# Retention, convolution and attention transformer layers with expert-choice mixture of experts

A Trainium2 kernel in Tile, and a series of changes to it. Each change is traced through the code, then its result is given.

The kernel runs its stages one after another, holding activations in tagged SBUF slots `R0` to `R32` and `T0` upward and PSUM slots `B…` and `D…`, each tag with one slot. Weights stream in through `wunits`: a DMA loads a raw unit into the next place of `raw_ring`, and `split` has ScalarE and VectorE turn it into a high and a low half in a `W` slot for the three-product matmuls of `mm3`. Matmul results leave PSUM by ScalarE or VectorE, and intermediate rows pass through DRAM tensors such as `x3_d` and `hf_d`. The last stage picks 128 tokens for each of 16 experts, gathers their rows, runs the expert and scatter-adds the result, with the last expert added through a one-hot matmul. Semaphores generated from the data dependences order the engines, and a slot passes to the next tile of its tag only after every access to the present one.

## The inputs

The reference program's inputs, by name, type and shape:

~~~text
x: float32 [1, 1024, 1024]
mem: float32 [1, 256, 1024]
positions: int32 [1, 1024]
norm_mix_w: float32 [1024]
w_in: float32 [1024, 2560]
conv_w: float32 [31, 512]
conv_b: float32 [512]
conv_ln_w: float32 [512]
conv_ln_b: float32 [512]
ret_gn_w: float32 [512]
w_out: float32 [1024, 1024]
norm_xattn_w: float32 [1024]
norm_mem_w: float32 [1024]
xq_w: float32 [1024, 1024]
xkv_w: float32 [1024, 2048]
xo_w: float32 [1024, 1024]
norm_mlp_w: float32 [1024]
mlp_up_w: float32 [1024, 4096]
mlp_down_w: float32 [4096, 1024]
norm_f_w: float32 [1024]
c_2: float32 [1, 1024]
ctx_2: float32 [1, 256, 1024]
c_ctx_2: float32 [1024]
w_ada_2: float32 [1, 1024, 6144]
b_ada_2: float32 [1, 6144]
g_mix_2: float32 [1, 1024]
w_in_2: float32 [1, 1024, 2304]
conv_w_2: float32 [1, 3, 512]
sink_2: float32 [1, 8]
w_out_2: float32 [1, 1024, 1024]
g_ffn_2: float32 [1, 1024]
w_router_2: float32 [1, 1024, 16]
w_gate_2: float32 [1, 16, 1024, 1024]
w_up_2: float32 [1, 16, 1024, 1024]
w_down_2: float32 [1, 16, 1024, 1024]
g_final_2: float32 [1024]
~~~

## The kernel

This version passes the check below. Parts that the changes do not touch are left out, as marked.

~~~python
import math
from contextlib import ExitStack
import numpy as np
import concourse.bass as bass
import concourse.tile as tile
from concourse import mybir
from concourse._compat import with_exitstack
F32 = mybir.dt.float32
F32R = mybir.dt.float32r
BF = mybir.dt.bfloat16
I32 = mybir.dt.int32
U32 = mybir.dt.uint32
AF = mybir.ActivationFunctionType
OP = mybir.AluOpType
AX = mybir.AxisListType
EPS = 1e-6
MLP_CHUNKS = [2, 2] + [4] * 7
D = 1024
S = 1024
HALF = 512
NEG = -1.0e30
INV_FREQ = [1.0, 0.5623413324356079, 0.3162277638912201, 0.17782793939113617,
# ... lines 23 to 27 left out
def tile_kernel(ctx: ExitStack, tc: tile.TileContext, d, out, stop=None, dbg=None):
    nc = tc.nc
    pe, act, dve, pool = nc.tensor, nc.scalar, nc.vector, nc.gpsimd
    cst = ctx.enter_context(tc.tile_pool(name="cst", bufs=1))
    sb = ctx.enter_context(tc.tile_pool(name="sb", bufs=1))
    psum = ExitStack()
    ps = [psum.enter_context(tc.tile_pool(name="psA", bufs=1, space=bass.MemoryType.PSUM))]
    def new_psum(name):
        psum.close()
        ps[0] = psum.enter_context(tc.tile_pool(name=name, bufs=1, space=bass.MemoryType.PSUM))
    ctx.callback(psum.close)
    dr = ctx.enter_context(tc.tile_pool(name="dr", bufs=1, space=bass.MemoryType.DRAM))
    cnt = [0]
    def nm(s):
        cnt[0] += 1
        return f"{s}_{cnt[0]}"
    def R(i, shape, dt=F32, name="r"):
        return sb.tile(shape, dt, tag=f"R{i}", bufs=1, name=nm(name))
    def T(i, shape, dt=F32, name="t"):
        return sb.tile(shape, dt, tag=f"T{i}", bufs=1, name=nm(name))
    def B(i, name="b"):
        return ps[0].tile([128, 512], F32, tag=f"B{i}", bufs=1, name=nm(name))
    class Ring:
        def __init__(self, items):
            self.items, self.n = list(items), 0
        def __call__(self):
            self.n += 1
            return self.items[(self.n - 1) % len(self.items)]
    tn = {}
    def tiny(shape, role=None, ring=32):
        n = tn.get(role, 0)
        tn[role] = n + 1
        return sb.tile(shape, F32, tag=f"y{role or ''}{n % ring}", bufs=1, name=nm("y"))
    ident = cst.tile([128, 128], F32, name="ident")
    with tc.high_priority(offset=4500):
        nc.sync.dma_start(ident, d["ident"])
    small = cst.tile([128, 216], F32, name="small")
    with tc.high_priority(offset=4000):
        nc.sync.dma_start(small, d["small"])
    kc = cst.tile([128, 40], F32, name="kc")
    nc.sync.dma_start(kc, d["kconst"])
    convw = small[:, 0:124].rearrange("p (c w) -> p c w", c=4)
    convb = small[:, 124:128]
    convw2 = small[:, 128:140].rearrange("p (c w) -> p c w", c=4)
    cvec = small[:, 140:156]
    g_in, g_x, g_mlp, g_mem, g_mix, g_ffn = (small[:, 156 + 8 * i:164 + 8 * i] for i in range(6))
# ... lines 74 to 79 left out
    def bcast(t, src, n):
        nc.sync.dma_start(t, bass.AP(tensor=src.tensor, offset=src.offset, ap=[[0, 128], [1, n]]))
        return t
    def bc(i, src, n=1024):
        return bcast(R(i, [128, n], name="bc"), src, n)
    def split(hi, lo, src):
        act.activation(hi, src, AF.Copy)
        dve.tensor_sub(lo, src, hi.bitcast(F32))
    raw_ring = [Ring([("raw", i) for i in range(3)])]
    w_ring = [Ring(range(5))]
    def raw_unit(src):
        pre, i = raw_ring[0]()
        raw = sb.tile([128, 1024], F32, tag=f"{pre}{i}", bufs=1, name=nm("raw"))
        nc.sync.dma_start(raw, src)
        return raw
    def wunits(src, i0, n, ahead=1500):
        res = []
        with tc.high_priority(offset=ahead):
            for u in range(i0, i0 + n):
                raw = raw_unit(src[u])
                w = sb.tile([128, 2, 1024], F32R, tag=f"W{w_ring[0]()}", bufs=1, name=nm("w"))
                split(w[:, 0, :], w[:, 1, :], raw)
                res.append(w)
        return res
    def mm3(out_, l, r, first, last):
        pe.matmul(out_, l[0], r[0], start=first, stop=False)
        pe.matmul(out_, l[0], r[1], start=False, stop=False)
        pe.matmul(out_, l[1], r[0], start=False, stop=last)
    def tm_part(p, lhs, units, k0, first, last):
        n = 2 * len(units)
        for k in range(n):
            w = units[k // 2]
            o = (k % 2) * 512
            mm3(p, lhs(k0 + k), (w[:, 0, o:o + 512], w[:, 1, o:o + 512]), first and k == 0, last and k == n - 1)
    def tm_block(p, lhs, units):
        tm_part(p, lhs, units, 0, True, True)
    def fm_block(p, unit, rhs, n=512):
        for k in range(8):
            mm3(p[:, :n], (unit[:, 0, k * 128:(k + 1) * 128], unit[:, 1, k * 128:(k + 1) * 128]),
                rhs(k), k == 0, k == 7)
    def rsqrt_of(ss, scale, n=1, eps=EPS):
        v = tiny([128, n])
        dve.tensor_scalar(v, ss, scale, eps, op0=OP.mult, op1=OP.add)
        s = tiny([128, n])
        act.activation(s, v, AF.Sqrt)
        r = tiny([128, n])
        dve.reciprocal(r, s)
        a = tiny([128, n])
        dve.tensor_mul(a, r, r)
        dve.tensor_mul(a, a, v)
        dve.tensor_scalar(a, a, -0.5, 1.5, op0=OP.mult, op1=OP.add)
        r2 = tiny([128, n])
        dve.tensor_mul(r2, r, a)
        return r2
    junk = cst.tile([128, 1024], BF, name="junk")
    def sumsq(x):
        ss = tiny([128, 1])
        act.activation(junk, x, AF.Square, accum_out=ss)
        return ss
    def row_rstd(x):
        return rsqrt_of(sumsq(x), 1.0 / D)
    def unit_rows(x):
        dve.tensor_scalar(x, x, row_rstd(x), None, op0=OP.mult)
        return x
    def scaled(dst, x, r, gain):
        dve.scalar_tensor_tensor(dst, x, r, gain, op0=OP.mult, op1=OP.mult)
        return dst
    tmod = Ring([4, 5, 7])
    def evac_split(hi, lo, p, gain=None, shift=None):
        if gain is None:
            act.activation(hi, p, AF.Copy)
            dve.tensor_sub(lo, p, hi.bitcast(F32))
        elif shift is None:
            act.activation(hi, p, AF.Copy, scale=gain)
            dve.scalar_tensor_tensor(lo, p, gain, hi.bitcast(F32), op0=OP.mult, op1=OP.subtract)
        else:
            n = p.shape[-1]
            f = T(tmod(), [128, n], name="mod")
            act.activation(f, p, AF.Identity, scale=gain, bias=shift)
            dve.tensor_copy(hi, f)
            dve.tensor_sub(lo, f, hi.bitcast(F32))
    def col(c, k):
        return None if c is None else c[:, k:k + 1]
    def to_fm(xs, regs, banks, name="hT", gain=None, shift=None):
        res = []
        for k, reg in enumerate(regs):
            p = B(banks(), "ptT")
            for j, x in enumerate(xs):
                pe.transpose(p[:, j * 128:(j + 1) * 128], x[:, k * 128:(k + 1) * 128], ident)
            h = R(reg, [128, 2, 512], F32R, name=name)
            evac_split(h[:, 0, :], h[:, 1, :], p, col(gain, k), col(shift, k))
            res.append(h)
        return res
    def fm_pairs(xs, regs, banks, gain, shift=None):
        res = []
        for kp in range(4):
# ... lines 176 to 187 left out
        return res
    def pair_rhs(hP, sl):
        def f(k):
            h = hP[k // 2]
            return (h[:, k % 2, 0, sl], h[:, k % 2, 1, sl])
        return f
    def fm_one(x, regs, banks, parts=(0, 1), res=None, gain=None, shift=None):
        res = {} if res is None else res
        for kp in parts:
            p = B(banks(), "pt1")
            for kk in range(4):
                k = 4 * kp + kk
                pe.transpose(p[:, kk * 128:(kk + 1) * 128], x[:, k * 128:(k + 1) * 128], ident)
            h = R(regs[kp], [128, 2, 512], F32R, name="x1T")
            if gain is None:
                evac_split(h[:, 0, :], h[:, 1, :], p)
            else:
                f = T(tmod(), [128, 512], name="mod")
                for kk in range(4):
                    k, cs_ = 4 * kp + kk, rows(kk)
                    act.activation(f[:, cs_], p[:, cs_], AF.Identity, scale=col(gain, k), bias=col(shift, k))
                dve.tensor_copy(h[:, 0, :], f)
                dve.tensor_sub(h[:, 1, :], f, h[:, 0, :].bitcast(F32))
            res[kp] = h
        def f(k):
            h = res[k // 4]
            o = (k % 4) * 128
            return (h[:, 0, o:o + 128], h[:, 1, o:o + 128])
        return f, res
    def tile_of(hT, t):
        half, j = divmod(t, 4)
        def f(k):
            h = hT[half][k]
            return (h[:, 0, j * 128:(j + 1) * 128], h[:, 1, j * 128:(j + 1) * 128])
        return f
    def half_of(hT, half):
        def f(k):
            h = hT[half][k]
            return (h[:, 0, :], h[:, 1, :])
        return f
    def rows(t, n=1):
        return slice(t * 128, (t + n) * 128)
    def dbg_store(name, ap, src):
        if dbg is not None and name in dbg:
            nc.gpsimd.dma_start(dbg[name][ap], src)
    def load(t, src):
        nc.sync.dma_start(t, src)
        return t
    def store(dst, t):
        nc.sync.dma_start(dst, t)
    def dram(shape, name, dt=F32):
        return dr.tile(shape, dt, name=name)
    H = {0: list(range(0, 8)), 1: list(range(8, 16))}
# ... lines 241 to 251 left out
    pos_i = cst.tile([128, 8], I32, name="pos_i")
    load(pos_i, d["positions"])
    posf = cst.tile([128, 8], F32, name="posf")
# ... lines 255 to 259 left out
    TWO_PI = 2 * math.pi
# ... lines 261 to 263 left out
    MAGIC = 12582912.0
    def turns(k, a, unit):
        dve.tensor_scalar(k, a, 1.0 / (TWO_PI * unit), MAGIC, op0=OP.mult, op1=OP.add)
        dve.tensor_scalar(k, k, MAGIC, unit, op0=OP.subtract, op1=OP.mult)
    def less(a, k, c):
        dve.scalar_tensor_tensor(a, k, -c, a, op0=OP.mult, op1=OP.add)
# ... lines 270 to 316 left out
    for t in range(8):
# ... lines 318 to 322 left out
        A = T(4 + 2 * (t % 2), [128, 512], name="rotA")
# ... lines 324 to 328 left out
        A = A.rearrange("p (g h f) -> p g h f", g=16, h=2)
# ... lines 330 to 336 left out
    def v_tile(t):
        p = B(pv_ring(), "v")
        tm_block(p, tile_of(hT, t), uv)
        r2 = T(tr2(), [128, 512], name="vt")
        act.activation(r2, p, AF.Copy)
        store(v_d[t], r2)
    M = load(R(21, [128, 8, 128], name="M"), d["decay"].rearrange("p (h i) -> p h i", h=8))
# ... lines 344 to 347 left out
    def retention(t):
# ... lines 349 to 352 left out
        qr = load(R(4 + t % 2, [128, 2, 512], name="qr"), qr_d[t])
        qkt, rg = qr[:, 0, :], qr[:, 1, :]
        vt = load(T(t % 2, [128, 512], name="vl"), v_d[t])
        p = B(2, "qkT")
        for b in range(4):
            pe.transpose(p[:, b * 128:(b + 1) * 128], qkt[:, b * 128:(b + 1) * 128], ident)
        qkT = qkTs[0][:, t % 2, :]
        act.activation(qkT, p, AF.Copy)
        for hh in range(4):
            hs = slice(32 * hh, 32 * hh + 32)
            act.activation(qbd[hs, :, hh, :], p[hs, 0:256].rearrange("p (b i) -> p b i", b=2), AF.Copy)
        PT = []
        for b in range(2):
            p = B(3 + b, "sc")
            pe.matmul(p, qkT[:, (2 + b) * 128:(3 + b) * 128], qbd[:, b].rearrange("p h i -> p (h i)"), start=True, stop=True)
            pf = T(2 + b, [128, 512], name="pf")
# ... lines 369 to 371 left out
        for b in range(2):
            p = B(3 + b, "yin")
            for q in range(2):
                ps_ = slice(q * 256, (q + 1) * 256)
                pe.matmul(p[:, ps_], vt[:, rows(2 * b + q)], PT[b][:, ps_], start=True, stop=True)
            pv = p.rearrange("p (q h i) -> p q h i", q=2, h=2)
            for r in range(2):
                act.activation(yF[64 * r:64 * r + 64, 2 * b:2 * b + 2, :], pv[64 * r:64 * r + 64, :, r, :], AF.Copy)
        p = B(2, "yT")
        for q in range(4):
            pe.transpose(p[:, q * 128:(q + 1) * 128], yF[:, q, :], ident)
        yt = T(5, [128, 8, 64], name="yt")
        p3 = p.rearrange("p (h e) -> p h e", h=8)
        if t > 0:
# ... lines 386 to 390 left out
            dve.tensor_mul(yx, px.rearrange("p (h e) -> p h e", h=8), xi[:, :, None].to_broadcast([128, 8, 64]))
            dve.tensor_add(yt, p3, yx)
        else:
            dve.tensor_copy(yt, p3)
        if t < 7:
            kz = T(6, [128, 8, 32], name="kz")
# ... lines 397 to 400 left out
            for b in range(2):
                vs = slice(b * 256, (b + 1) * 256)
                pe.matmul(p[:, vs], kzf[:, rows(b)], vt[:, vs], start=True, stop=True)
            p4 = p.rearrange("p (b h e) -> p b h e", b=2, h=4)
            for hh in range(4):
                hs = slice(32 * hh, 32 * hh + 32)
                act.activation(kvm[hs, :, hh, :], p4[hs, :, hh, :], AF.Copy)
            if t == 0:
                dve.tensor_copy(St, kvm.rearrange("p b h e -> p (b h e)"))
            else:
                for b in range(2):
                    vs = slice(b * 256, (b + 1) * 256)
                    dve.scalar_tensor_tensor(St[:, vs], St[:, vs], g128[:, b:b + 1], kvm[:, b].rearrange("p h e -> p (h e)"),
                                             op0=OP.mult, op1=OP.add)
        st = tiny([128, 8, 6], "bst", 1)
        with tc.high_priority(offset=200):
            mv = tiny([128, 8, 2], "bmv", 2)
            for h in range(8):
                dve.bn_stats(st[:, h, :], yt[:, h, :])
            for h in range(8):
                dve.bn_aggr(mv[:, h, :], st[:, h, :])
            r = rsqrt_of(mv[:, :, 1], 1.0, n=8)
            for h in range(8):
                dve.tensor_scalar(yt[:, h, :], yt[:, h, :], mv[:, h, 0:1], r[:, h:h + 1], op0=OP.subtract, op1=OP.mult)
            ytf = yt.rearrange("p h e -> p (h e)")
            dve.tensor_mul(ytf, rg, ytf)
        store(yr_d[t], ytf)
    for t in range(8):
        v_tile(t)
    ug = wunits(d["w_in_tm"], 0, 4)
    def rg_tile(t):
        p = B(pv_ring(), "rg")
        tm_block(p, tile_of(hT, t), ug)
        r2 = T(tr2(), [128, 512], name="rg")
        act.activation(r2, p, AF.Silu)
        store(qr_d[t][:, 1, :], r2)
    for t in range(4):
        rg_tile(t)
    for t in range(4):
        retention(t)
        rg_tile(4 + t)
    for t in range(4, 8):
        retention(t)
    H = {0: [0, 1, 2, 3, 8, 9, 10, 11], 1: [4, 5, 6, 7, 12, 13, 14, 15]}
    ptl = Ring([6, 7])
    zr = Ring([0, 1, 2, 3])
    def merged_ret(half):
        yr = [R(17 + 2 * half + i, [128, 2, 512], name="yr") for i in range(2)]
        for j in range(4):
            load(yr[j // 2][:, j % 2, :], yr_d[half * 4 + j])
        return to_fm([yr[j // 2][:, j % 2, :] for j in range(4)], H[half][:4], ptl, name="mT", gain=g_ret)
    def merged_conv(half):
# ... lines 453 to 457 left out
        for j in range(4):
            p = B(ptl(), "yc")
            for c in range(4):
                pe.transpose(p[:, c * 128:(c + 1) * 128], yh[c // 2][:, c % 2, rows(j)], ident)
            st = tiny([128, 6])
            mv = tiny([128, 2])
            dve.bn_stats(st, p)
            dve.bn_aggr(mv, st)
            r = rsqrt_of(mv[:, 1:2], 1.0)
            z = R(zr(), [128, 512], name="z")
            dve.tensor_scalar(z, p, mv[:, 0:1], r, op0=OP.subtract, op1=OP.mult)
            zs.append(z)
        con = []
# ... lines 471 to 484 left out
    for h in range(4):
# ... lines 486 to 489 left out
        kt = R(24 + h, [128, 2, 512], F32R, name="Kt")
        evac_split(kt[:, 0, :], kt[:, 1, :], p)
        Kt.append(kt)
    for nb in range(2):
# ... lines 494 to 503 left out
    def add_out(src, units_src, act_T, tiles, dst_d, name, hxr):
        for nb in range(2):
            uni = wunits(units_src, 4 * nb, 4)
            cs = slice(nb * 512, (nb + 1) * 512)
            for t in tiles:
                x = load(hxr(), src[rows(t), cs])
                p = B(pm(), "wo")
                tm_block(p, tile_of(act_T, t), uni)
                dve.tensor_add(x, p, x)
                store(dst_d[rows(t), cs], x)
                dbg_store(name, (rows(t), cs), x)
    def hx_place():
        return T(hxT(), [128, 512], name="hx")
    def normed(src, half, g, regs, hregs, name):
        xs = []
        for j in range(4):
            x = load(R(regs[j], [128, 1024], name="hin"), src[rows(half * 4 + j), :])
            xs.append(unit_rows(x))
        return to_fm(xs, hregs, pt, name=name, gain=g)
    h1_d = dram([1024, 1024], "h1_d")
    h2_d = dram([1024, 1024], "h2_d")
    HIN = [17, 18, 19, 20]
# ... lines 526 to 530 left out
    def xattn(half):
        oT = []
        for h in range(4):
# ... lines 534 to 542 left out
            for jp in range(2):
# ... lines 544 to 555 left out
                P = T(Pring(), [128, 2, 256], name="P")
# ... lines 557 to 565 left out
            PT = []
# ... lines 567 to 594 left out
    ones = cst.tile([128, 1], F32, name="ones")
    dve.memset(ones, 1.0)
    cs = cst.tile([128, 16], F32, name="cs")
# ... lines 598 to 621 left out
    UT = {0: [16, 21, 22, 23], 1: [17, 18, 19, 20]}
    ch0 = 0
    for ch, fbs in enumerate(MLP_CHUNKS):
# ... lines 625 to 652 left out
        if 1 <= ch < 7:
            mod_group(2 * ch - 2)
            mod_group(2 * ch - 1)
    def row_bc(i, r):
        return bc(i, mod_d[r:r + 1, :])
    def gain_of(i, src, r, tmp):
        a = row_bc(i, r)
        g = bc(tmp, src)
        dve.scalar_tensor_tensor(a, a, 1.0, g, op0=OP.add, op1=OP.mult)
        return a
    wf = bc(32, d["norm_f_w"])
    modc = cst.tile([128, 4, 8], F32, name="modc")
    for i, r in enumerate((1, 0, 7, 6)):
        load(modc[:, i, :], mod_d[r:r + 1, :].rearrange("o (k p) -> p (o k)", k=8))
    for i in (0, 2):
        dve.scalar_tensor_tensor(modc[:, i, :], modc[:, i, :], 1.0, g_mix, op0=OP.add, op1=OP.mult)
    a1, sh1, ca1, csh = (modc[:, i, :] for i in range(4))
    x2_d = dram([1024, 1024], "x2_d")
    hT2 = {}
    Z = [4, 5, 6, 7, 16, 17, 18, 19]
    zs = []
    for t in range(8):
# ... lines 675 to 678 left out
        s2 = sumsq(x)
        r = rsqrt_of(s1, 1.0 / D)
        q2 = tiny([128, 1])
        dve.tensor_mul(q2, r, r)
        dve.tensor_mul(q2, q2, s2)
        r2 = rsqrt_of(q2, 1.0 / D)
        r3 = tiny([128, 1])
        dve.tensor_mul(r3, r, r2)
        z = R(Z[t], [128, 1024], name="z")
        dve.tensor_scalar(z, x, r3, None, op0=OP.mult)
        act.activation(x, x, AF.Copy, scale=r)
        store(x2_d[rows(t), :], x)
        zs.append(z)
# ... lines 692 to 694 left out
    def rotate(dst, p, nh, t):
        pv = p.rearrange("p (g f) -> p g f", f=32)
        A = T(2, [128, nh * 64], name="rA")
        Bt = T(3, [128, nh * 64], name="rB")
        dve.tensor_mul(A.rearrange("p (g f) -> p g f", f=32), pv,
                       rope[:, 0, t, None, :].to_broadcast([128, 2 * nh, 32]))
        dve.tensor_mul(Bt.rearrange("p (g f) -> p g f", f=32), pv,
                       rope[:, 1, t, None, :].to_broadcast([128, 2 * nh, 32]))
        A = A.rearrange("p (h x f) -> p h x f", h=nh, x=2)
# ... lines 704 to 708 left out
    def kv_tile(lhs, uni, t, kdst, vdst):
# ... lines 710 to 718 left out
            rotate(kr, p[:, 0:128], 2, t)
        else:
            act.activation(kr, p[:, 0:128], AF.Copy)
        kd = wk.rearrange("p (h l i e) -> p h l i e", h=2, l=2, i=2)
        kr3 = kr.rearrange("p (h e) -> p h e", h=2)
        for i in range(2):
            act.activation(kd[:, :, 0, i, :], kr3, AF.Copy)
            dve.tensor_sub(kd[:, :, 1, i, :], kr3, kd[:, :, 0, 0, :].bitcast(F32))
        pp = B(pt(), "kT")
        for i in range(4):
            pe.transpose(pp[:, rows(i)], wk[:, rows(i)].bitcast(F32), ident)
        for i in range(4):
            act.activation(kdst[i], pp[:, rows(i)], AF.Copy)
        v2 = vdst.rearrange("p (h l e) -> p h l e", h=2, l=2)
        pv = p[:, 128:256].rearrange("p (h e) -> p h e", h=2)
        with tc.high_priority(offset=100):
            evac_split(v2[:, :, 0, :], v2[:, :, 1, :], pv)
    K2 = [R(24 + i, [128, 1024], F32R, name="K2") for i in range(4)]
    K2c = R(22, [128, 4, 256], F32R, name="K2c")
    V2 = [R(i, [128, 4, 256], F32R, name="V2") for i in (23, 20, 21)]
    q_d = [dram([128, 512], f"q_{t}") for t in range(8)]
    def kv_latent(t, uni):
        kv_tile(tile_of(hT2, t), uni, t, [K2[i][:, rows(t)] for i in range(4)], V2[1 + t // 4][:, t % 4, :])
    def q_tile(t, uni):
        p = B(pm(), "q2")
        tm_block(p, tile_of(hT2, t), uni)
        qr = T(t % 2, [128, 512], name="qr")
        rotate(qr, p, 8, t)
        store(q_d[t], qr)
    ukv = wunits(d["w_in2_kv"], 0, 2)
    for t in range(4):
        kv_latent(t, ukv)
    for t in range(2):
        hcT = fm_one(cx[t], [14, 15], pt, gain=ca1, shift=csh)[0]
        kv_tile(hcT, ukv, None, [K2c[:, i, rows(t)] for i in range(4)], V2[0][:, t, :])
    hT2[1] = to_fm(zs[4:], H[1], pt, name="hT2", gain=a1, shift=sh1)
# ... lines 755 to 760 left out
    sink8 = cst.tile([128, 8], F32, name="sink8")
    bcast(sink8, d["sink"], 8)
    nsink = cst.tile([128, 8], F32, name="nsink")
    dve.tensor_scalar(nsink, sink8, -1.0, None, op0=OP.mult)
    wmr = T(7, [128, 512], F32R, name="wmr")
    wm = load(T(8, [128, 512], name="wm"), d["wmask"])
    act.activation(wmr, wm, AF.Copy)
    identr = wmr[:, 384:512]
    at_d = [dram([512, 512], f"at_{h}") for h in range(2)]
    new_psum("psB")
    PO = Ring([5])
    PTB = Ring([6, 7])
    pT = Ring([(0, 1), (2, 3)])
    w_ring[0] = Ring(range(4))
    PW = sb.tile([128, 3, 640], F32, tag="W4", bufs=1, name="PW")
    def p_place(kv, i):
        if kv == 0:
            return R(28 + i, [128, 640], name="P2")
        return R(18, [128, 640], name="P2") if i == 3 else PW[:, i, :]
    def attention(t):
        qt = load(T(6, [128, 512], name="qt"), q_d[t])
        qT = R([19, 32][t % 2], [128, 4, 2, 128], F32R, name="qT2")
        p = B(PTB(), "q2T")
        for i in range(4):
            pe.transpose(p[:, rows(i)], qt[:, rows(i)], ident)
        p4 = p.rearrange("p (h i) -> p h i", h=4)
        for r in range(2):
            src = p4[64 * r:64 * r + 64, :, :]
            act.activation(qT[0:64, :, r, :], src, AF.Copy)
            dve.tensor_sub(qT[64:128, :, r, :], src, qT[0:64, :, r, :].bitcast(F32))
        qT = qT.rearrange("p h r i -> p (h r) i")
        lo, hi = max(t - 1, 0), min(t + 1, 7)
        nl = (hi - lo + 1) * 128
        m0 = 0 if t > 0 else 128
        for kv in range(2):
            Pl = []
            for hp in range(2):
                sm = tiny([128, 4, 2])
                nmx = tiny([128, 2])
                h0 = 4 * kv + 2 * hp
                for jj in range(2):
                    h = h0 + jj
                    s2 = ps[0].tile([128, 1024], F32, tag=f"D{jj}", bufs=1, name=nm("s2"))
                    pc, pl, sc = s2[:, 256:512], s2[:, 512:512 + nl], s2[:, 256:512 + nl]
                    pe.matmul(pl, identr, wmr[:, m0:m0 + nl], start=True, stop=False)
                    for l in range(2):
                        pe.matmul(pl, qT[:, h, :], K2[2 * kv + l][:, lo * 128:lo * 128 + nl],
                                  start=False, stop=(l == 1))
                    for l in range(2):
                        pe.matmul(pc, qT[:, h, :], K2c[:, 2 * kv + l, :], start=(l == 0), stop=(l == 1))
                    mx = tiny([128, 1])
                    with tc.high_priority(offset=1000):
                        dve.tensor_reduce(mx, sc, axis=AX.X, op=OP.max)
                        dve.scalar_tensor_tensor(nmx[:, jj:jj + 1], mx, -0.125, nsink[:, h:h + 1], op0=OP.mult, op1=OP.min)
                    P = p_place(kv, 2 * hp + jj)
                    act.activation(P[:, :256 + nl], sc, AF.Exp, bias=nmx[:, jj:jj + 1], scale=0.125,
                                   accum_out=sm[:, 0, jj:jj + 1])
                    Pl.append(P)
                dve.tensor_add(sm[:, 2, :], sink8[:, h0:h0 + 2], nmx)
                act.activation(sm[:, 1, :], sm[:, 2, :], AF.Exp)
                rs = tiny([128, 2])
                dve.tensor_add(rs, sm[:, 0, :], sm[:, 1, :])
                dve.reciprocal(rs, rs)
                for jj in range(2):
                    P = Pl[2 * hp + jj]
                    dve.tensor_scalar(P[:, :256 + nl], P[:, :256 + nl], rs[:, jj:jj + 1], None, op0=OP.mult)
            nkb = 2 + (hi - lo + 1)
            po = B(PO(), "o2")
            for kb in range(nkb):
                p = B(PTB(), "P2T")
                for i in range(4):
                    pe.transpose(p[:, rows(i)], Pl[i][:, rows(kb)], ident)
                i0, i1 = pT()
                ph, pl_ = T(i0, [128, 512], F32R, name="P2h"), T(i1, [128, 512], F32R, name="P2l")
                evac_split(ph, pl_, p)
                vt = kb if kb < 2 else 4 + lo + kb - 2
                vv = V2[vt // 4][:, vt % 4, kv * 128:(kv + 1) * 128]
# ... lines 838 to 843 left out
            cor = T(4, [128, 512], name="cor")
            act.activation(cor[64:128, :], po[64:128, :], AF.Copy)
            att = T(5, [128, 512], name="att")
            dve.tensor_add(att[0:64, :], po[0:64, :], cor[64:128, :])
            ao = at_d[t // 4][kv * 256:(kv + 1) * 256, rows(t % 4)].rearrange("(h e) i -> e h i", h=4)
            store(ao, att[0:64, :].rearrange("p (h i) -> p h i", h=4))
    for t in range(8):
        attention(t)
    c_d = {}
    pmc = Ring([0])
    for c in range(4):
        uni = wunits(d["w_in2_fm"], 3 * c, 3)
        uc = R(16, [128, 1024], name="u2")
        yc = R(17, [128, 1024], name="y2")
        for half in range(2):
            sl = slice(half * HALF, (half + 1) * HALF)
            g = T(8, [128, 512], name="cg")
            p = B(pmc(), "cg")
            fm_block(p, uni[0], half_of(hT2, half))
            with tc.high_priority(offset=2000):
                act.activation(g, p, AF.Copy)
            p = B(pmc(), "hv")
            fm_block(p, uni[1], half_of(hT2, half))
            with tc.high_priority(offset=2000):
                dve.tensor_mul(uc[:, sl], p, g)
        with tc.high_priority(offset=2000):
            dve.tensor_scalar(yc, uc, convw2[:, c, 1:2], None, op0=OP.mult)
            dve.scalar_tensor_tensor(yc[:, 1:], uc[:, :1023], convw2[:, c, 0:1], yc[:, 1:], op0=OP.mult, op1=OP.add)
            dve.scalar_tensor_tensor(yc[:, :1023], uc[:, 1:], convw2[:, c, 2:3], yc[:, :1023], op0=OP.mult, op1=OP.add)
        c_d[c] = dram([128, 1024], f"c_{c}")
        for half in range(2):
            sl = slice(half * HALF, (half + 1) * HALF)
            p = B(pmc(), "bg")
            fm_block(p, uni[2], half_of(hT2, half))
            with tc.high_priority(offset=2000):
                dve.tensor_mul(yc[:, sl], p, yc[:, sl])
            store(c_d[c][:, sl], yc[:, sl])
    w_ring[0] = Ring(range(5))
    new_psum("psC")
    gt1 = row_bc(16, 2)
    a2 = gain_of(17, d["g_ffn"], 4, 32)
    sh2 = row_bc(32, 3)
    x3_d = dram([1024, 1024], "x3_d")
    hf_d = dram([1024, 1024], "hf_d")
# ... lines 888 to 891 left out
    modc2 = cst.tile([128, 2, 8], F32, name="modc2")
    for i, r in enumerate((4, 3)):
        load(modc2[:, i, :], mod_d[r:r + 1, :].rearrange("o (k p) -> p (o k)", k=8))
    dve.scalar_tensor_tensor(modc2[:, 0, :], modc2[:, 0, :], 1.0, g_ffn, op0=OP.add, op1=OP.mult)
    p = B(7, "lb")
    for k in range(8):
        pe.matmul(p[:, :16], modc2[:, 1, k:k + 1].to_broadcast([128, 128]), wr[:, k, :], start=(k == 0), stop=(k == 7))
    lbias = cst.tile([128, 16], F32, name="lbias")
    act.activation(lbias, p[:, :16], AF.Copy)
    dve.tensor_mul(wr, wr, modc2[:, 0, :, None].to_broadcast([128, 8, 16]))
    pw = Ring([0, 1, 2, 3])
# ... lines 903 to 906 left out
    def mixed(half):
# ... lines 908 to 920 left out
        for nb in range(2):
            uni = wunits(d["w_out2_tm"], 4 * nb, 4)
            for j in range(4):
# ... lines 924 to 926 left out
                tm_block(p, tile_of(m2, t), uni)
                sl = slice(nb * 512, (nb + 1) * 512)
                g = T(gtr(), [128, 512], name="gated")
                dve.tensor_mul(g, p, gt1[:, sl])
                dve.tensor_add(x[:, sl], g, x[:, sl])
                if nb == 0:
                    continue
                fT = R(fTr(), [128, 8, 128], name="x3T")
                for b in range(2):
                    p = B(pr_(), "x3T")
                    for i in range(4):
                        pe.transpose(p[:, rows(i)], x[:, rows(4 * b + i)], ident)
                    act.activation(fT[:, 4 * b:4 * b + 4, :].rearrange("p k i -> p (k i)"), p, AF.Copy)
                pl = B(pr_(), "lg")
                for k in range(8):
                    pe.matmul(pl[:, :16], fT[:, k, :], wr[:, k, :], start=(k == 0), stop=(k == 7))
                r = row_rstd(x)
                dve.scalar_tensor_tensor(af[:, j, :], pl[:, :16], r, lbias, op0=OP.mult, op1=OP.add)
                store(x3_d[rows(t), :], x)
                dbg_store("x3", (rows(t), slice(0, 1024)), x)
                scaled(x, x, r, a2)
                dve.tensor_add(x, x, sh2)
                store(hf_d[rows(t), :], x)
        mx = tiny([128, 4])
        dve.tensor_reduce(mx, af, axis=AX.X, op=OP.max)
        dve.tensor_sub(af, af, mx[:, :, None].to_broadcast([128, 4, 16]))
        act.activation(af, af, AF.Exp)
        sm = tiny([128, 4])
        dve.tensor_reduce(sm, af, axis=AX.X, op=OP.add)
        dve.reciprocal(sm, sm)
        dve.tensor_mul(af, af, sm[:, :, None].to_broadcast([128, 4, 16]))
# ... lines 958 to 963 left out
    for j in range(4):
        pe.transpose(p[:48, rows(j)], aff[:, j, :], ident)
    act.activation(aT, p[:48, :], AF.Copy)
    top = T(5, [48, 3, 128], name="top")
    G, Iu, If = top[:, 0, :], top[:, 1, :].bitcast(U32), top[:, 2, :]
    for r in range(16):
        sl = slice(8 * r, 8 * r + 8)
        dve.max(G[:, sl], aT)
        dve.max_index(Iu[:, sl], G[:, sl], aT)
        if r < 15:
            dve.match_replace(out=aT, in_to_replace=G[:, sl], in_values=aT, imm_value=-1.0)
    dve.tensor_scalar(If, Iu, kc[:48, 38:39], None, op0=OP.add)
    p = B(4, "GT")
    pe.transpose(p[:, 0:48], G, ident[:48, :48])
# ... lines 978 to 980 left out
    A = gi[:, :, 0, :]
    p = B(5, "rev")
    pe.matmul(p[:, :96], anti, gi.rearrange("p a h e -> p (a h e)"), start=True, stop=True)
    bd = T(1, [128, 2, 3, 16], name="bd")
    dve.tensor_copy(bd.rearrange("p a h e -> p (a h e)"), p[:, :96])
    bv = bd[:, :, 2, :]
    GT = cst.tile([128, 16], F32, name="GT")
    IT = cst.tile([128, 16], U32, name="IT")
    pick = T(2, [128, 2, 16], name="pick")
    dve.tensor_sub(pick[:, 1, :], A[:, 1, :], bv[:, 1, :])
    dve.tensor_tensor(pick[:, 0, :], A[:, 0, :], bv[:, 0, :], op=OP.is_ge)
    dve.tensor_mul(pick[:, 1, :], pick[:, 1, :], pick[:, 0, :])
    dve.tensor_add(IT, pick[:, 1, :], bv[:, 1, :])
    dve.tensor_max(GT, A[:, 0, :], bv[:, 0, :])
    it_last = cst.tile([128, 1], F32, name="it_last")
    dve.tensor_add(it_last, pick[:, 1, 15:16], bv[:, 1, 15:16])
    raw_ring[0] = Ring([("R", i) for i in H[0] + [24, 25, 26, 27, 18, 19, 20, 21]]
                       + [("raw", i) for i in range(3)] + [("R", i) for i in H[1] + [32]])
    PTB = Ring([6, 7])
    gt2 = row_bc(16, 5)
    pga = Ring([0, 1, 2, 3])
    sar = Ring([0, 1])
    xT = {}
    def gather(e):
        xs = R(28, [128, 1024], name="xs")
        nc.gpsimd.indirect_dma_start(out=xs, out_offset=None, in_=hf_d,
                                     in_offset=bass.IndirectOffsetOnAxis(ap=IT[:, e:e + 1], axis=0))
        xT[e] = fm_one(xs, [29, 30], PTB)[0]
    gather(0)
    for e in range(16):
        hh = R(31, [128, 1024], name="hh")
        hreg = [22, 23]
        hT_, hres = None, {}
        for nb in range(2):
            sl = slice(nb * 512, (nb + 1) * 512)
            ua = wunits(d["experts"], e * 24 + nb * 8, 4, 1500 if e + nb else 1)
            p = B(pga(), "ga")
            tm_block(p, xT[e], ua)
            sa = T(sar(), [128, 512], name="sa")
            act.activation(sa, p, AF.Silu)
            uu = wunits(d["experts"], e * 24 + nb * 8 + 4, 4)
            p = B(pga(), "up")
            tm_block(p, xT[e], uu)
            dve.tensor_mul(hh[:, sl], p, sa)
            hT_, hres = fm_one(hh, hreg, PTB, parts=(nb,), res=hres)
        if e < 15:
            gather(e + 1)
        yy = R(17, [128, 1024], name="yy")
        pd = [B(4 + nb, "dn") for nb in range(2)]
        for kp in range(2):
            for nb in range(2):
                ud = wunits(d["experts"], e * 24 + 16 + kp * 4 + nb * 2, 2)
                tm_part(pd[nb], hT_, ud, 4 * kp, kp == 0, kp == 1)
        for nb in range(2):
            sl = slice(nb * 512, (nb + 1) * 512)
            dve.scalar_tensor_tensor(yy[:, sl], pd[nb], GT[:, e:e + 1], gt2[:, sl], op0=OP.mult, op1=OP.mult)
        if e < 15:
            nc.gpsimd.indirect_dma_start(out=x3_d, out_offset=bass.IndirectOffsetOnAxis(ap=IT[:, e:e + 1], axis=0),
                                         in_=yy, in_offset=None, compute_op=OP.add)
    gf = bc(28, d["g_final"])
    iota = bc(29, d["iota"])
    hot = R(31, [128, 1024], F32R, name="hot")
    dve.tensor_scalar(hot, iota, it_last, None, op0=OP.is_equal)
    yr = sb.tile([128, 2, 1024], F32R, tag=f"W{w_ring[0]()}", bufs=1, name=nm("yr"))
    for nb in range(2):
        sl = slice(nb * 512, (nb + 1) * 512)
        split(yr[:, 0, sl], yr[:, 1, sl], yy[:, sl])
    pf_ = Ring([6, 7, 0, 1, 2, 3])
    xs = [raw_unit(x3_d[rows(t), :]) for t in range(8)]
    for t in range(8):
        x = xs[t]
        for nb in range(2):
            sl = slice(nb * 512, (nb + 1) * 512)
            p = B(pf_(), "fin")
            for l in range(2):
                pe.matmul(p, hot[:, rows(t)], yr[:, l, sl], start=(l == 0), stop=(l == 1))
            dve.tensor_add(x[:, sl], p, x[:, sl])
        scaled(x, x, row_rstd(x), gf)
        store(out[rows(t), :], x)
def _tm(W, cols):
    K = W.shape[0]
    res = []
    for c0 in cols:
        b = W[:, c0:c0 + 512].reshape(K // 256, 2, 128, 512)
        res.append(np.transpose(b, (0, 2, 1, 3)).reshape(K // 256, 128, 1024))
    return np.ascontiguousarray(np.concatenate(res, 0))
def _fm(W, cols):
    res = []
    for c0 in cols:
        b = W[:, c0:c0 + 128].reshape(-1, 8, 128, 128)
        res.append(np.transpose(b, (0, 2, 1, 3)).reshape(-1, 128, 1024))
    return np.ascontiguousarray(np.concatenate(res, 0))
def _colp(v):
    return np.ascontiguousarray(v.reshape(-1, 128).T)
def _constants():
# ... lines 1076 to 1078 left out
    kc = np.zeros((128, 40), np.float32)
    sc = 32.0 ** -0.5
    kc[:, 0:8] = np.exp(lg[None, :] * (127 - p)[:, None])
    kc[:, 8:16] = np.exp(lg[None, :] * (p + 1)[:, None]) * sc
    for b in range(2):
        kc[:, 16 + b] = np.exp(lg[4 * b + p // 32] * 128)
    for hh in range(4):
        kc[:, 18 + hh] = (p // 32 == hh)
    kc[:, 38] = 512.0 * (p >= 32)
    kc[:, 22:38] = np.array(INV_FREQ, np.float32)[None, :]
# ... lines 1089 to 1091 left out
    M = np.zeros((128, 8, 128), np.float64)
    for hh in range(8):
        M[:, hh, :] = np.where(same, np.exp(lg[hh] * np.abs(i - j)), np.where(j < i, np.exp(lg[hh] * np.maximum(i - j, 0)), 0.0)) * sc
    row = np.repeat(np.arange(16), 64).astype(np.float32)
    col = np.tile(np.arange(64), 16).astype(np.float32)
# ... lines 1097 to 1103 left out
    wm[:, 384:512] = np.eye(128)
    return {"ident": np.eye(128, dtype=np.float32), "iota": np.arange(1024, dtype=np.float32), "anti": np.ascontiguousarray(np.eye(128, dtype=np.float32)[::-1]), "kconst": kc, "rope": rope, "wmask": wm,
            "decay": M.reshape(128, 1024).astype(np.float32)}
def layout(inputs):
# ... lines 1108 to 1131 left out
    W = f["w_in"]
# ... lines 1133 to 1148 left out
    W = f["w_in_2"][0]
# ... lines 1150 to 1164 left out
def build(shapes, stop=None, dbg=None):
    import concourse.bacc as bacc
    nc = bacc.Bacc("TRN2", target_bir_lowering=False, num_devices=1)
    d = {n: nc.dram_tensor(n, s, dt, kind="ExternalInput").ap() for n, (s, dt) in shapes.items()}
    out = nc.dram_tensor("out_0_dram", (S, D), F32, kind="ExternalOutput").ap()
    dd = {n: nc.dram_tensor(n, s, F32, kind="ExternalOutput").ap() for n, s in (dbg or {}).items()}
    with tile.TileContext(nc) as tc:
        tile_kernel(tc, d, out, stop=stop, dbg=dd)
    return nc
def kernel(**inputs):
    from concourse.bass_utils import run_bass_kernel_spmd as _run
    arrays = layout(inputs)
    nc = build({n: (v.shape, mybir.dt.from_np(v.dtype)) for n, v in arrays.items()})
    r = _run(nc, [arrays], core_ids=[0])
    return r.results[0]["out_0_dram"].reshape(1, S, D)
~~~

## The check

Each version is built for the chip and then run in the instruction-level simulator with its race detector on. The run must end, and the outputs must be finite and agree with the reference within bounds. A version can fail by a data race (a PSUM bank conflict among them), a semaphore race, a deadlock, NaN or inf, wrong values, a read of memory that it has not written, or a refusal by the build. The simulator fills memory that was never written with NaN and refuses most reads of bytes that still belong to an earlier tile. Tile gives a tile its slot at its first write; tiles of one tag take their slots in the order in which the code first writes them, while other ready work may be reordered; a deadlock over slots is found when the kernel is built.

## Change 1, to the kernel above

This one passes the check and is taken as given; a later change starts from it.

~~~diff
--- before.py
+++ after.py
@@ -731,8 +731,7 @@
             act.activation(kdst[i], pp[:, rows(i)], AF.Copy)
         v2 = vdst.rearrange("p (h l e) -> p h l e", h=2, l=2)
         pv = p[:, 128:256].rearrange("p (h e) -> p h e", h=2)
-        with tc.high_priority(offset=100):
-            evac_split(v2[:, :, 0, :], v2[:, :, 1, :], pv)
+        evac_split(v2[:, :, 0, :], v2[:, :, 1, :], pv)
     K2 = [R(24 + i, [128, 1024], F32R, name="K2") for i in range(4)]
     K2c = R(22, [128, 4, 256], F32R, name="K2c")
     V2 = [R(i, [128, 4, 256], F32R, name="V2") for i in (23, 20, 21)]
~~~

## Change 2, on top of change 1

~~~diff
--- before.py
+++ after.py
@@ -413,17 +413,16 @@
                     dve.scalar_tensor_tensor(St[:, vs], St[:, vs], g128[:, b:b + 1], kvm[:, b].rearrange("p h e -> p (h e)"),
                                              op0=OP.mult, op1=OP.add)
         st = tiny([128, 8, 6], "bst", 1)
-        with tc.high_priority(offset=200):
-            mv = tiny([128, 8, 2], "bmv", 2)
-            for h in range(8):
-                dve.bn_stats(st[:, h, :], yt[:, h, :])
-            for h in range(8):
-                dve.bn_aggr(mv[:, h, :], st[:, h, :])
-            r = rsqrt_of(mv[:, :, 1], 1.0, n=8)
-            for h in range(8):
-                dve.tensor_scalar(yt[:, h, :], yt[:, h, :], mv[:, h, 0:1], r[:, h:h + 1], op0=OP.subtract, op1=OP.mult)
-            ytf = yt.rearrange("p h e -> p (h e)")
-            dve.tensor_mul(ytf, rg, ytf)
+        mv = tiny([128, 8, 2], "bmv", 2)
+        for h in range(8):
+            dve.bn_stats(st[:, h, :], yt[:, h, :])
+        for h in range(8):
+            dve.bn_aggr(mv[:, h, :], st[:, h, :])
+        r = rsqrt_of(mv[:, :, 1], 1.0, n=8)
+        for h in range(8):
+            dve.tensor_scalar(yt[:, h, :], yt[:, h, :], mv[:, h, 0:1], r[:, h:h + 1], op0=OP.subtract, op1=OP.mult)
+        ytf = yt.rearrange("p h e -> p (h e)")
+        dve.tensor_mul(ytf, rg, ytf)
         store(yr_d[t], ytf)
     for t in range(8):
         v_tile(t)
@@ -808,9 +807,8 @@
                     for l in range(2):
                         pe.matmul(pc, qT[:, h, :], K2c[:, 2 * kv + l, :], start=(l == 0), stop=(l == 1))
                     mx = tiny([128, 1])
-                    with tc.high_priority(offset=1000):
-                        dve.tensor_reduce(mx, sc, axis=AX.X, op=OP.max)
-                        dve.scalar_tensor_tensor(nmx[:, jj:jj + 1], mx, -0.125, nsink[:, h:h + 1], op0=OP.mult, op1=OP.min)
+                    dve.tensor_reduce(mx, sc, axis=AX.X, op=OP.max)
+                    dve.scalar_tensor_tensor(nmx[:, jj:jj + 1], mx, -0.125, nsink[:, h:h + 1], op0=OP.mult, op1=OP.min)
                     P = p_place(kv, 2 * hp + jj)
                     act.activation(P[:, :256 + nl], sc, AF.Exp, bias=nmx[:, jj:jj + 1], scale=0.125,
                                    accum_out=sm[:, 0, jj:jj + 1])
@@ -993,8 +991,10 @@
     dve.tensor_max(GT, A[:, 0, :], bv[:, 0, :])
     it_last = cst.tile([128, 1], F32, name="it_last")
     dve.tensor_add(it_last, pick[:, 1, 15:16], bv[:, 1, 15:16])
-    raw_ring[0] = Ring([("R", i) for i in H[0] + [24, 25, 26, 27, 18, 19, 20, 21]]
-                       + [("raw", i) for i in range(3)] + [("R", i) for i in H[1] + [32]])
+    places = [("R", i) for i in H[0] + [24, 25, 26, 27, 18, 19, 20, 21]] + [("raw", i) for i in range(3)] + [("R", i) for i in H[1] + [32]]
+    raw_ring[0] = Ring(places)
+    raw_ring[0].first = places[:5] + [("R", i) for i in (22, 23, 17, 31)]
+    raw_ring[0].n = 5
     PTB = Ring([6, 7])
     gt2 = row_bc(16, 5)
     pga = Ring([0, 1, 2, 3])
~~~

The change drops the priority blocks around `retention`'s normalisation and `attention`'s row maximum, and gives the expert `raw_ring` a `places` list, a `first` attribute and a start at `n = 5`. Two things are to be checked: whether every place `Ring.__call__` then returns is free of tiles still to be read, and whether `sc` in `D0` and `D1` is held until its maximum and `Exp` are done.

`Ring.__call__` uses only `self.items` and `self.n`; the attribute `first` is stored and never consulted. With `n = 5` the first call returns `places[5]`, which is `R9`, and the cycle has 28 places: `R0` to `R15`, `R18` to `R21`, `R24` to `R27`, `R32` and three `raw` slots. The expert loop keeps `gt2` in `R16`, `yy` in `R17`, `hT_` in `R22` and `R23`, `xs` in `R28`, `xT` in `R29` and `R30`, `hh` in `R31`. None is a ring place, and nothing after the ring is built reads an earlier `R` tile. Each expert unit is read only by its own `split`, and the eight closing units take eight different places.

`s2` is 1024 fp32, two banks of the 2 KiB that the Trainium skill's PSUM page gives. `pc` and `pl` lie in different banks, so one group's start does not clear the other. `dve.tensor_reduce` reads `sc`, `nmx` follows from `mx`, and `Exp` needs `nmx`. The next `s2` of that tag starts with `pe.matmul(pl, identr`, a first write that waits for both readers. In `retention`, `yt` waits in `T5` for its store likewise.

Verdict: it passes the check.

Result: the version passed the check.

## Change 3, on top of change 2

~~~diff
--- before.py
+++ after.py
@@ -857,16 +857,13 @@
             g = T(8, [128, 512], name="cg")
             p = B(pmc(), "cg")
             fm_block(p, uni[0], half_of(hT2, half))
-            with tc.high_priority(offset=2000):
-                act.activation(g, p, AF.Copy)
+            act.activation(g, p, AF.Copy)
             p = B(pmc(), "hv")
             fm_block(p, uni[1], half_of(hT2, half))
-            with tc.high_priority(offset=2000):
-                dve.tensor_mul(uc[:, sl], p, g)
-        with tc.high_priority(offset=2000):
-            dve.tensor_scalar(yc, uc, convw2[:, c, 1:2], None, op0=OP.mult)
-            dve.scalar_tensor_tensor(yc[:, 1:], uc[:, :1023], convw2[:, c, 0:1], yc[:, 1:], op0=OP.mult, op1=OP.add)
-            dve.scalar_tensor_tensor(yc[:, :1023], uc[:, 1:], convw2[:, c, 2:3], yc[:, :1023], op0=OP.mult, op1=OP.add)
+            dve.tensor_mul(uc[:, sl], p, g)
+        dve.tensor_scalar(yc, uc, convw2[:, c, 1:2], None, op0=OP.mult)
+        dve.scalar_tensor_tensor(yc[:, 1:], uc[:, :1023], convw2[:, c, 0:1], yc[:, 1:], op0=OP.mult, op1=OP.add)
+        dve.scalar_tensor_tensor(yc[:, :1023], uc[:, 1:], convw2[:, c, 2:3], yc[:, :1023], op0=OP.mult, op1=OP.add)
         c_d[c] = dram([128, 1024], f"c_{c}")
         for half in range(2):
             sl = slice(half * HALF, (half + 1) * HALF)
@@ -991,12 +988,9 @@
     dve.tensor_max(GT, A[:, 0, :], bv[:, 0, :])
     it_last = cst.tile([128, 1], F32, name="it_last")
     dve.tensor_add(it_last, pick[:, 1, 15:16], bv[:, 1, 15:16])
-    places = [("R", i) for i in H[0] + [24, 25, 26, 27, 18, 19, 20, 21]] + [("raw", i) for i in range(3)] + [("R", i) for i in H[1] + [32]]
-    raw_ring[0] = Ring(places)
-    raw_ring[0].first = places[:5] + [("R", i) for i in (22, 23, 17, 31)]
-    raw_ring[0].n = 5
+    raw_ring[0] = Ring([("R", i) for i in list(range(8, 16)) + list(range(0, 8))] + [("raw", i) for i in range(3)])
     PTB = Ring([6, 7])
-    gt2 = row_bc(16, 5)
+    gt2 = row_bc(30, 5)
     pga = Ring([0, 1, 2, 3])
     sar = Ring([0, 1])
     xT = {}
@@ -1036,8 +1030,8 @@
         if e < 15:
             nc.gpsimd.indirect_dma_start(out=x3_d, out_offset=bass.IndirectOffsetOnAxis(ap=IT[:, e:e + 1], axis=0),
                                          in_=yy, in_offset=None, compute_op=OP.add)
-    gf = bc(28, d["g_final"])
-    iota = bc(29, d["iota"])
+    gf = bc(16, d["g_final"])
+    iota = bc(18, d["iota"])
     hot = R(31, [128, 1024], F32R, name="hot")
     dve.tensor_scalar(hot, iota, it_last, None, op0=OP.is_equal)
     yr = sb.tile([128, 2, 1024], F32R, tag=f"W{w_ring[0]()}", bufs=1, name=nm("yr"))
~~~

The change drops three of the four priority blocks of 2000 in the `w_in2_fm` loop, gives the expert `raw_ring` nineteen places, and moves `gt2` to `R30`, `gf` to `R16` and `iota` to `R18`. Two things are to be checked: whether each place of the new `raw_ring` is free of tiles still to be read, and whether `gt2` and the `fm_one` tiles of `gather` can share `R30` over all experts.

The ring's nineteen places are `R8` to `R15`, `R0` to `R7` and `raw0` to `raw2`. The loop's other `R` tiles lie in `R17`, `R22`, `R23` and `R28` to `R31`, and each expert unit is read only by its own `split`, so the places themselves are free.

`gt2 = row_bc(30, 5)` fills `R30` before `gather(0)`. It is read by `dve.scalar_tensor_tensor(yy[:, sl], pd[nb], GT[:, e:e + 1], gt2[:, sl]` at every expert, up to 15. `fm_one(xs, [29, 30], PTB)` puts k 4 to 7 of `xT[0]` into `R30`, whose first write waits for that last read. `yy` needs `pd`, `hT_` and `hh`, and `hh` needs the `ga` block of expert 0, which needs k 4 to 7. The circle closes.

Units 0 and 1, for k 0 to 3, are consumed; units 2 and 3 keep two of five `W` slots. Unit 7 waits for unit 2's slot and unit 8 for unit 3's. Their raw tiles stay in `R15` and `R0`, so the loads of units 26 and 27, nineteen later, wait there, and the build deadlocks.

Verdict: it deadlocks.

Result: the version deadlocked.

~~~text
DeadlockException: Deadlock detected!
Tile raw_2979_16239 (needed by I-16240, InstDMACopy from kernel.py::93) is waiting for a slot of tag 'R0' of pool 'sb' (bufs=1); all of that tag's slots are held by raw_2927_16006.
Tile raw_2987_16281 (needed by I-16282, InstDMACopy from kernel.py::93) is waiting for a slot of tag 'R3' of pool 'sb' (bufs=1); all of that tag's slots are held by raw_2933_16021.
Tile raw_3000_16340 (needed by I-16341, InstDMACopy from kernel.py::93) is waiting for a slot of tag 'raw0' of pool 'sb' (bufs=1); all of that tag's slots are held by raw_2956_16130.
Tile raw_3004_16372 (needed by I-16373, InstDMACopy from kernel.py::93) is waiting for a slot of tag 'raw1' of pool 'sb' (bufs=1); all of that tag's slots are held by raw_2958_16135.
[cut]
~~~

## Change 4, on top of change 2

~~~diff
--- before.py
+++ after.py
@@ -857,16 +857,13 @@
             g = T(8, [128, 512], name="cg")
             p = B(pmc(), "cg")
             fm_block(p, uni[0], half_of(hT2, half))
-            with tc.high_priority(offset=2000):
-                act.activation(g, p, AF.Copy)
+            act.activation(g, p, AF.Copy)
             p = B(pmc(), "hv")
             fm_block(p, uni[1], half_of(hT2, half))
-            with tc.high_priority(offset=2000):
-                dve.tensor_mul(uc[:, sl], p, g)
-        with tc.high_priority(offset=2000):
-            dve.tensor_scalar(yc, uc, convw2[:, c, 1:2], None, op0=OP.mult)
-            dve.scalar_tensor_tensor(yc[:, 1:], uc[:, :1023], convw2[:, c, 0:1], yc[:, 1:], op0=OP.mult, op1=OP.add)
-            dve.scalar_tensor_tensor(yc[:, :1023], uc[:, 1:], convw2[:, c, 2:3], yc[:, :1023], op0=OP.mult, op1=OP.add)
+            dve.tensor_mul(uc[:, sl], p, g)
+        dve.tensor_scalar(yc, uc, convw2[:, c, 1:2], None, op0=OP.mult)
+        dve.scalar_tensor_tensor(yc[:, 1:], uc[:, :1023], convw2[:, c, 0:1], yc[:, 1:], op0=OP.mult, op1=OP.add)
+        dve.scalar_tensor_tensor(yc[:, :1023], uc[:, 1:], convw2[:, c, 2:3], yc[:, :1023], op0=OP.mult, op1=OP.add)
         c_d[c] = dram([128, 1024], f"c_{c}")
         for half in range(2):
             sl = slice(half * HALF, (half + 1) * HALF)
@@ -991,24 +988,22 @@
     dve.tensor_max(GT, A[:, 0, :], bv[:, 0, :])
     it_last = cst.tile([128, 1], F32, name="it_last")
     dve.tensor_add(it_last, pick[:, 1, 15:16], bv[:, 1, 15:16])
-    places = [("R", i) for i in H[0] + [24, 25, 26, 27, 18, 19, 20, 21]] + [("raw", i) for i in range(3)] + [("R", i) for i in H[1] + [32]]
-    raw_ring[0] = Ring(places)
-    raw_ring[0].first = places[:5] + [("R", i) for i in (22, 23, 17, 31)]
-    raw_ring[0].n = 5
+    raw_ring[0] = Ring([("R", i) for i in list(range(8, 16)) + list(range(0, 8))] + [("raw", i) for i in range(3)])
     PTB = Ring([6, 7])
-    gt2 = row_bc(16, 5)
+    gt2 = row_bc(30, 5)
     pga = Ring([0, 1, 2, 3])
     sar = Ring([0, 1])
     xT = {}
     def gather(e):
-        xs = R(28, [128, 1024], name="xs")
+        xs = R(16 + e % 2, [128, 1024], name="xs")
         nc.gpsimd.indirect_dma_start(out=xs, out_offset=None, in_=hf_d,
                                      in_offset=bass.IndirectOffsetOnAxis(ap=IT[:, e:e + 1], axis=0))
-        xT[e] = fm_one(xs, [29, 30], PTB)[0]
+        b = 18 + 2 * (e % 2)
+        xT[e] = fm_one(xs, [b, b + 1], PTB)[0]
     gather(0)
     for e in range(16):
-        hh = R(31, [128, 1024], name="hh")
-        hreg = [22, 23]
+        hh = R(22 + e % 2, [128, 1024], name="hh")
+        hreg = [24 + 2 * (e % 2), 25 + 2 * (e % 2)]
         hT_, hres = None, {}
         for nb in range(2):
             sl = slice(nb * 512, (nb + 1) * 512)
@@ -1024,7 +1019,7 @@
             hT_, hres = fm_one(hh, hreg, PTB, parts=(nb,), res=hres)
         if e < 15:
             gather(e + 1)
-        yy = R(17, [128, 1024], name="yy")
+        yy = R(28 + e % 2, [128, 1024], name="yy")
         pd = [B(4 + nb, "dn") for nb in range(2)]
         for kp in range(2):
             for nb in range(2):
@@ -1036,8 +1031,8 @@
         if e < 15:
             nc.gpsimd.indirect_dma_start(out=x3_d, out_offset=bass.IndirectOffsetOnAxis(ap=IT[:, e:e + 1], axis=0),
                                          in_=yy, in_offset=None, compute_op=OP.add)
-    gf = bc(28, d["g_final"])
-    iota = bc(29, d["iota"])
+    gf = bc(16, d["g_final"])
+    iota = bc(18, d["iota"])
     hot = R(31, [128, 1024], F32R, name="hot")
     dve.tensor_scalar(hot, iota, it_last, None, op0=OP.is_equal)
     yr = sb.tile([128, 2, 1024], F32R, tag=f"W{w_ring[0]()}", bufs=1, name=nm("yr"))
~~~

The change drops three of the four `w_in2_fm` priority blocks of 2000, moves `gt2`, `gf`, `iota` and the `raw_ring` places, and alternates `xs`, `xT`, `hh`, `hT_` and `yy` between slots by expert parity. Two things are to be checked: whether the alternating slots are disjoint from `gt2` in `R30` and the `raw_ring` places, and whether `gf`, `iota` and `hot` leave the last `yy` intact until `split` reads it.

The ring cycles `R8` to `R15`, `R0` to `R7` and `raw0` to `raw2`. By parity, `xs` uses `R16` or `R17`, `xT` a pair from `R18` to `R21`, `hh` `R22` or `R23`, `hT_` a pair from `R24` to `R27`, and `yy` `R28` or `R29`. `gt2` alone has `R30` through its 32 reads. No tag appears twice. Within a tag, expert e + 2 follows expert e: `xT[e]` is last read by its second `up` block, `hT_` by `tm_part`, `yy` by its scatter, all earlier in the code, so each slot edge runs forward. Two scatters in a row now read different slots, but both write the one tile `x3_d`, and that dependence makes the later wait for the earlier. In the `w_in2_fm` loop each `B0` read needs only its own block and earlier tiles, so that order is forward too.

Expert 15 is odd, so its `yy` is in `R29`, and no scatter follows it. `gf` takes `R16`, last held by `xs` of expert 14; `iota` takes `R18`, last held by `xT[14]`; `hot` takes `R31`. `yr` uses a `W` slot and the eight closing raw units use eight ring places. Nothing is written to `R29` before `split(yr[:, 0, sl], yr[:, 1, sl], yy[:, sl])` reads it.

Verdict: it passes the check.

Result: the version passed the check.
